# Two-layer modulated transformer with feed-forward and hybrid attention mixers

A Trainium2 kernel in Tile, and a series of changes to it. Each change is traced through the code, then its result is given.

Each of two layers runs a feed-forward block `ffn`, a mixer (`mix0` or `mix1`) and a second `ffn` over 512 tokens (256 from the output projections of `mix1` on), with the residual kept transposed in eight `xT` tiles. TensorE multiplies float32r operands that `split` cuts into a high and a low part, so `mm3` issues three products per block into PSUM banks: three slots under tag `mm` and five under tag `at`. `mods` computes shift, scale and gate vectors into the single tile `modT`, which `norm_half` and `residual` read as per-partition scalars. Weights arrive by DMA through `rawp` and `hsp`, while most activations, keys, queries and values share the `act` slots and mixer outputs the `ot` slots. No semaphore is written by hand: the framework orders instructions from the tile reads and writes it records, and a tile waits for a slot until an earlier tile of its tag is released.

## The inputs

The reference program's inputs, by name, type and shape:

~~~text
x: float32 [1, 256, 1024]
c: float32 [1, 1024]
ctx: float32 [1, 256, 1024]
c_ctx: float32 [1024]
w_mod: float32 [2, 1024, 9216]
b_mod: float32 [2, 9216]
ffn1_w_gate: float32 [2, 1024, 2816]
ffn1_w_up: float32 [2, 1024, 2816]
ffn1_w_down: float32 [2, 2816, 1024]
ffn2_w_gate: float32 [2, 1024, 2816]
ffn2_w_up: float32 [2, 1024, 2816]
ffn2_w_down: float32 [2, 2816, 1024]
ab_w_in: float32 [1, 1024, 2304]
ab_w_out: float32 [1, 1024, 1024]
a_q_norm: float32 [1, 64]
a_k_norm: float32 [1, 64]
a_sink: float32 [1, 8]
b_q_norm: float32 [1, 64]
b_k_norm: float32 [1, 64]
b_lambda_q1: float32 [1, 64]
b_lambda_k1: float32 [1, 64]
b_lambda_q2: float32 [1, 64]
b_lambda_k2: float32 [1, 64]
b_sub_norm: float32 [1, 128]
cd_w_in: float32 [1, 1024, 2592]
cd_w_out: float32 [1, 1024, 1024]
c_q_a_norm: float32 [1, 768]
c_kv_a_norm: float32 [1, 256]
c_w_uq: float32 [1, 768, 768]
c_w_ukv: float32 [1, 256, 1024]
c_q_nope_norm: float32 [1, 64]
c_q_rope_norm: float32 [1, 32]
c_k_nope_norm: float32 [1, 64]
c_k_rope_norm: float32 [1, 32]
d_q_norm: float32 [1, 64]
d_k_norm: float32 [1, 64]
d_rpb: float32 [1, 8, 15, 31]
~~~

## The kernel

This version passes the check below. Parts that the changes do not touch are left out, as marked.

~~~python
import math
from contextlib import ExitStack
import concourse.bass as bass
import concourse.tile as tile
from concourse import mybir
from concourse._compat import with_exitstack
F32 = mybir.dt.float32
R32 = mybir.dt.float32r
I32 = mybir.dt.int32
AF = mybir.ActivationFunctionType
ALU = mybir.AluOpType
AX = mybir.AxisListType
PSUM = bass.MemoryType.PSUM
P = 128
D = 1024
KC = 8
SEQ = 256
NTOK = 512
NF = 22
HD = 64
EPS = 1e-6
NEG = -1e30
HALF = (slice(0, 256), slice(256, 512))
LAM_INIT = 0.8 - 0.6 * math.exp(-0.3 * 0)
SHARED = {"gqn": "gaq", "gqr": "gak", "gkn": "gbq", "gkr": "gbk", "rqrc": "raqc",
          "rqrs": "raqs", "rkrc": "rakc", "rkrs": "raks", "krope": "rbqc", "cos32": "rbqs", "sin32": "rbkc",
          "cmask": "wmask"}
@with_exitstack
def tile_hybrid_dit(ctx: ExitStack, tc: tile.TileContext, I, out, dbg=None):
    nc = tc.nc
    V, S, T, Q = nc.vector, nc.scalar, nc.tensor, nc.sync
    cst = ctx.enter_context(tc.tile_pool(name="cst", bufs=1))
    xp = ctx.enter_context(tc.tile_pool(name="xp", bufs=8))
    hp = ctx.enter_context(tc.tile_pool(name="hp", bufs=8))
    rawp = ctx.enter_context(tc.tile_pool(name="rawp", bufs=3))
    hsp = ctx.enter_context(tc.tile_pool(name="hsp", bufs=4))
    wk = ctx.enter_context(tc.tile_pool(name="wk", bufs=4))
    prp = ctx.enter_context(tc.tile_pool(name="prp", bufs=6))
    small = ctx.enter_context(tc.tile_pool(name="small", bufs=4))
    actp = ctx.enter_context(tc.tile_pool(name="actp", bufs=12))
    otp = ctx.enter_context(tc.tile_pool(name="otp", bufs=4))
    ptp = ctx.enter_context(tc.tile_pool(name="ptp", bufs=4))
    psp = ctx.enter_context(tc.tile_pool(name="psp", bufs=3, space=PSUM))
    MAIN = ("mps", "gps", "dps", "ops", "pak", "paq", "pbk", "pbv", "pbq", "pckv", "pcq", "puq", "pukv",
            "pdk", "pdq", "pdv")
    def bank(name):
        if name.rstrip("01") in MAIN:
            return psp.tile([P, 512], F32, tag="mm", name=name)
        return psp.tile([P, 512], F32, tag="at", name=name, bufs=5)
    def w2(name):
        return wk.tile([P, 512], F32, tag="w2", name=name)
    def big(name):
        return actp.tile([P, 2, 512], R32, tag="act", name=name)
    def sml(n, name):
        return small.tile([P, n], F32, tag=f"s{n}", name=name)
    def mul(out_, a, b):
        V.tensor_tensor(out=out_, in0=a, in1=b, op=ALU.mult)
    def add(out_, a, b):
        V.tensor_tensor(out=out_, in0=a, in1=b, op=ALU.add)
    def split(h, l, src):
        S.activation(h, src, AF.Copy)
        V.tensor_tensor(out=l, in0=src, in1=h.bitcast(F32), op=ALU.subtract)
    def mm(ps, a, b, start, stop):
        T.matmul(ps, a, b, start=start, stop=stop)
    def mm3(ps, ah, al, bh, bl, start, stop):
        mm(ps, ah, bh, start, False)
        mm(ps, ah, bl, False, False)
        mm(ps, al, bh, False, stop)
    def rsqrt(dst, src, n, inv):
        xe, hi = sml(n, "xe"), sml(n, "hi")
        t = sml(n, "nt")
        V.tensor_scalar(out=xe, in0=src, scalar1=inv, scalar2=EPS, op0=ALU.mult, op1=ALU.add)
        V.tensor_scalar(out=hi.bitcast(I32), in0=xe.bitcast(I32), scalar1=1, scalar2=None,
                        op0=ALU.logical_shift_right)
        V.tensor_scalar(out=dst.bitcast(I32), in0=hi.bitcast(I32), scalar1=-1.0,
                        scalar2=float(0x5F3759DF), op0=ALU.mult, op1=ALU.add)
        for _ in range(3):
            V.scalar_tensor_tensor(out=t, in0=dst, scalar=-0.5, in1=dst, op0=ALU.mult, op1=ALU.mult)
            mul(t, t, xe)
            V.scalar_tensor_tensor(out=dst, in0=t, scalar=1.5, in1=dst, op0=ALU.add, op1=ALU.mult)
    def load_exp_tables():
        tc.keep_in_program_order(S.preload_act_table_set("natural_log_exp_and_others"))
    def rsqrt_act(dst, src, n, inv):
        xe, t = sml(n, "xe"), sml(n, "nt")
        V.tensor_scalar(out=xe, in0=src, scalar1=inv, scalar2=EPS, op0=ALU.mult, op1=ALU.add)
        S.activation(t, xe, AF.Ln)
        S.activation(dst, t, AF.Exp, scale=-0.5)
        V.scalar_tensor_tensor(out=t, in0=dst, scalar=-0.5, in1=dst, op0=ALU.mult, op1=ALU.mult)
        mul(t, t, xe)
        V.scalar_tensor_tensor(out=dst, in0=t, scalar=1.5, in1=dst, op0=ALU.add, op1=ALU.mult)
    def const(name, shape, src=None, dt=F32):
        t = cst.tile(shape, dt, tag=SHARED.get(name, name), name=name)
        if src is not None:
            Q.dma_start(out=t, in_=src)
        return t
    def bcast(src, n):
        return bass.AP(tensor=src.tensor, offset=src.offset, ap=[[0, P], [1, n]])
    cvec = const("cvec", [16, P])
    Q.dma_start(out=cvec[0:8], in_=I["c"].rearrange("o (k p) -> (o k) p", p=P))
    Q.dma_start(out=cvec[8:16], in_=I["c_ctx"].rearrange("(k p) -> k p", p=P))
    ident = const("ident", [P, P], I["k_ident"])
    ones = const("ones", [P, P])
    V.memset(ones, 1.0)
    cT = const("cT", [P, KC, 32])
    V.memset(cT, 0.0)
    bmod = const("bmod", [P, 256])
    V.memset(bmod, 0.0)
    modT = const("modT", [P, 2, 2, 9, KC])
    S.activation(cvec, cvec, AF.Silu)
    cps = bank("cps")
    T.transpose(cps[:, :16], cvec, ident[:16, :16])
    for v in range(2):
        V.tensor_copy(cT[:, :, v], cps[:, 8 * v:8 * v + 8])
    def mods(l, m):
        b = bmod
        for v in range(2):
            Q.dma_start(out=b.rearrange("(c r) f -> r c f", r=32)[v],
                        in_=I["b_mod"][l, m * D:(m + 1) * D].rearrange("(c f) -> c f", c=4))
        ps = bank("mps")
        for k in range(KC):
            raw = rawp.tile([P, 1024], F32, tag="raw", name="mraw")
            Q.dma_start(out=raw, in_=I["w_mod"][l, k * P:(k + 1) * P, m * D:(m + 1) * D])
            for c in range(4):
                T.matmul(ps[32 * c:32 * c + 32, :256], cT[:, k, :], raw[:, 256 * c:256 * c + 256],
                         start=(k == 0), stop=(k == KC - 1), tile_position=(0, 32 * c))
        st = w2("mst")[:, :256]
        add(st, ps[:, :256], b)
        pt = bank("mpt")
        for s in range(2):
            T.transpose(pt[:, s * P:(s + 1) * P], st[:, s * P:(s + 1) * P], ident)
        pv = pt[:, :256].rearrange("p (s c r) -> p c s r", s=2, r=32)
        for v in range(2):
            dst = modT[:, l, v, m, :].rearrange("p (c s) -> p c s", s=2)
            if m in (1, 4, 7):
                V.tensor_scalar(out=dst, in0=pv[:, :, :, v], scalar1=1.0, scalar2=None, op0=ALU.add)
            elif m in (2, 8):
                V.tensor_scalar(out=dst, in0=pv[:, :, :, v], scalar1=0.5, scalar2=None, op0=ALU.mult)
            else:
                V.tensor_copy(dst, pv[:, :, :, v])
    def wblock(parts, n):
        raw = rawp.tile([P, 1024], F32, tag="raw", name="raw")
        for dst, src in parts(raw):
            Q.dma_start(out=dst, in_=src)
        hs = hsp.tile([P, 2, 1024], R32, tag="hs", name="hs")
        split(hs[:, 0, :n], hs[:, 1, :n], raw[:, :n])
        return hs
    def wcols(w, k0, nk, c0, nw):
        src = w[k0 * P:(k0 + nk) * P, c0:c0 + nw].rearrange("(k p) f -> p k f", p=P)
        hs = wblock(lambda raw: [(raw[:, :nk * nw].rearrange("p (k f) -> p k f", k=nk), src)], nk * nw)
        return hs.rearrange("p s n -> p s n")[:, :, :nk * nw].rearrange("p s (k f) -> p s k f", k=nk)
    xT = [xp.tile([P, NTOK], F32, tag="xT", name=f"xT{k}") for k in range(KC)]
    ssum = const("ssum", [P, NTOK])
    hT = [None] * KC
    def residual(l, m, dc, ps, cols, final, only_lat=False):
        for v in range(2):
            a = max(cols.start, HALF[v].start)
            e = min(cols.stop, HALF[v].stop)
            if a >= e:
                continue
            V.scalar_tensor_tensor(out=xT[dc][:, a:e], in0=ps[:, a:e], scalar=modT[:, l, v, m, dc:dc + 1],
                                   in1=xT[dc][:, a:e], op0=ALU.mult, op1=ALU.add)
        if final:
            if dc == 0:
                S.activation(ssum[:, cols], xT[dc][:, cols], AF.Square)
            else:
                sq = w2("sq")
                S.activation(sq[:, cols], xT[dc][:, cols], AF.Square)
                add(ssum[:, cols], ssum[:, cols], sq[:, cols])
    def norm_half(l, m, v, rs=None):
        if m in (0, 3, 6) and v == 0:
            for k in range(KC):
                hT[k] = hp.tile([P, 2, NTOK], R32, tag="hT", name="hT")
        if rs is None:
            st = bank("nst")
            for b in range(2):
                tb = slice(HALF[v].start + b * P, HALF[v].start + (b + 1) * P)
                mm(st[:, b:b + 1], ssum[:, tb], ones[:, 0:1], True, True)
            rs = sml(2, "rs")
            (rsqrt if m == 0 else rsqrt_act)(rs, st[:, 0:2], 2, 1.0 / D)
        bc = bank("nbc")
        for b in range(2):
            dg = small.tile([P, P], F32, tag="dg", name="dg", bufs=2)
            V.tensor_scalar(out=dg, in0=ident, scalar1=rs[:, b:b + 1], scalar2=None, op0=ALU.mult)
            mm(bc[:, b * P:(b + 1) * P], ones, dg, True, True)
        for k in range(KC):
            t = prp.tile([P, 256], F32, tag="pr", name="nrm")
            sh = modT[:, l, v, m, k:k + 1]
            V.scalar_tensor_tensor(out=t, in0=xT[k][:, HALF[v]], scalar=modT[:, l, v, m + 1, k:k + 1],
                                   in1=bc[:, :256], op0=ALU.mult, op1=ALU.mult)
            S.activation(hT[k][:, 0, HALF[v]], t, AF.Identity, bias=sh)
            V.scalar_tensor_tensor(out=hT[k][:, 1, HALF[v]], in0=t, scalar=sh,
                                   in1=hT[k][:, 0, HALF[v]].bitcast(F32), op0=ALU.add, op1=ALU.subtract)
    def ffn(l, wg, wu, wd, m_gate, halves, after, hooks=()):
        ntok = 256 * len(halves)
        hooks = dict(hooks)
        def pair(fp, halved):
            tl = {}
            for nm, w in (("g", wg), ("u", wu)):
                ps2 = [bank(f"{nm}ps{i}") for i in range(2)]
                blks = [wcols(w, 4 * b, 4, 256 * fp, 256) for b in range(2)]
                tl[nm] = (ps2, blks)
            rng = [HALF[v] for v in halves] if halved else [slice(0, ntok)]
            for sl in rng:
                for nm in "gu":
                    ps2, blks = tl[nm]
                    for b in range(2):
                        for i in range(2):
                            for k in range(4):
                                kk = 4 * b + k
                                mm3(ps2[i][:, sl], blks[b][:, 0, k, P * i:P * i + P], blks[b][:, 1, k, P * i:P * i + P],
                                    hT[kk][:, 0, sl], hT[kk][:, 1, sl], kk == 0, kk == KC - 1)
            res = []
            for i in range(2):
                sg, af = w2("sg"), w2("af")
                fi = (f0 + 2 * fp + i) % 8
                pl, tg = {6: (ptp, "pt"), 7: (otp, "ot")}.get(fi, (actp, "act"))
                ah = pl.tile([P, 2, 512], R32, tag=tg, name="ah")
                S.activation(sg[:, :ntok], tl["g"][0][i][:, :ntok], AF.Silu)
                mul(af[:, :ntok], sg[:, :ntok], tl["u"][0][i][:, :ntok])
                split(ah[:, 0, :ntok], ah[:, 1, :ntok], af[:, :ntok])
                res.append(ah)
            return res
        f0 = 0
        for part, npair in enumerate((6, 5)):
            acts = []
            for fp in range(npair):
                acts += pair(f0 // 2 + fp, part == 0 and fp == 0)
                for h in hooks.get(f0 // 2 + fp, ()):
                    h()
            nf = 2 * npair
            last = part == 1
            for dp in range(4):
                blks = [wcols(wd, f0 + b, min(4, nf - b), 256 * dp, 256) for b in range(0, nf, 4)]
                ps2 = [bank(f"dps{i}") for i in range(2)]
                rng = [HALF[v] for v in halves] if last and dp == 3 and len(halves) > 1 else [slice(0, ntok)]
                for sl in rng:
                    for b in range(0, nf, 4):
                        for i in range(2):
                            for f in range(min(4, nf - b)):
                                mm3(ps2[i][:, sl], blks[b // 4][:, 0, f, P * i:P * i + P],
                                    blks[b // 4][:, 1, f, P * i:P * i + P],
                                    acts[b + f][:, 0, sl], acts[b + f][:, 1, sl], b + f == 0, b + f == nf - 1)
                    for i in range(2):
                        residual(l, m_gate, 2 * dp + i, ps2[i], sl, last and after is not None)
                        if last and after is None:
                            emit_out(2 * dp + i)
                    if last and dp == 3 and after is not None:
                        for v in halves:
                            if HALF[v].start >= sl.start and HALF[v].stop <= sl.stop:
                                after(v)
            f0 += nf
    outs = {}
    def emit_out(dc):
        if dc % 4 == 0:
            outs["t"] = [wk.tile([P, 512], F32, tag="w2", name=f"ot{b}") for b in range(2)]
        for b in range(2):
            pt = bank("otp")
            T.transpose(pt[:, :P], xT[dc][:, b * P:(b + 1) * P], ident)
            o = outs["t"][b][:, (dc % 4) * P:(dc % 4 + 1) * P]
            if b:
                S.copy(o, pt[:, :P])
            else:
                V.tensor_copy(o, pt[:, :P])
            if dc % 2 == 1:
                c0 = (dc % 4 - 1) * P
                Q.dma_start(out=out[b * P:(b + 1) * P, (dc - 1) * P:(dc + 1) * P],
                            in_=outs["t"][b][:, c0:c0 + 256])
    mods(0, 1)
    mods(0, 0)
    ss0 = const("ss0", [P, 4])
    xin = []
    for tb in range(4):
        t = actp.tile([P, D], F32, tag="act", name=f"xin{tb}")
        src = I["x"][0] if tb < 2 else I["ctx"][0]
        Q.dma_start(out=t, in_=src[(tb % 2) * P:(tb % 2 + 1) * P, :])
        xin.append(t)
        sqt = actp.tile([P, D], F32, tag="act", name=f"xsq{tb}")
        S.activation(sqt, t, AF.Square, accum_out=ss0[:, tb:tb + 1])
    rs0 = const("rs0", [P, 4])
    rsqrt(rs0, ss0, 4, 1.0 / D)
    for k in range(KC):
        ps = bank("xps")
        for tb in range(4):
            T.transpose(ps[:, tb * P:(tb + 1) * P], xin[tb][:, k * P:(k + 1) * P], ident)
        V.tensor_copy(xT[k], ps)
    for v in range(2):
        norm_half(0, 0, v, rs0[:, 2 * v:2 * v + 2])
    def dump(name, ap):
        if dbg is not None and name in dbg:
            Q.dma_start(out=dbg[name], in_=ap)
    def gains(name, src, n, scale=None):
        t = const(name, [P, n], bcast(src, n))
        if scale is not None:
            V.tensor_scalar(out=t, in0=t, scalar1=scale, scalar2=None, op0=ALU.mult)
        return t
    def swapped(ap, nf):
        v = ap.rearrange("p (a h f) -> p a h f", h=2, f=nf)
        return v[:, :, ::-1, :]
    def rope_tables(name, g, n, cos, sin):
        nf = n // 4
        ct, st = const(name + "c", [P, 2, n]), const(name + "s", [P, 2, n])
        for tb in range(2):
            mul(ct[:, tb, :], cos[:, tb, :], g)
            mul(st[:, tb, :].rearrange("p (a h f) -> p a h f", h=2, f=nf),
                sin[:, tb, :].rearrange("p (a h f) -> p a h f", h=2, f=nf), swapped(g, nf))
        return ct, st
    def proj_tok(ps, blks, v, src, nk, per):
        for b in range(2):
            tb = slice(HALF[v].start + b * P, HALF[v].start + (b + 1) * P)
            for kk in range(nk):
                blk = blks[kk // per]
                mm3(ps[:, b, :], src[kk][:, 0, tb], src[kk][:, 1, tb],
                    blk[:, 0, kk % per, :], blk[:, 1, kk % per, :], kk == 0, kk == nk - 1)
# ... lines 314 to 341 left out
    def to_rows(parts, v, dst_of, idm, swap_of=None):
        nh = parts.shape[2]
        spf = []
        for b in range(2):
            sp = prp.tile([P, nh, 2, HD], R32, tag="pr", name="sp")
# ... lines 347 to 359 left out
    def values(ps, v, dst):
        n = ps.shape[2]
        for b in range(2):
            d = dst[:, 2 * v + b].rearrange("p s (r n) -> p s r n", n=n)
            src = ps[:, b].rearrange("p (o n) -> p o n", o=1).to_broadcast([P, P // n, n])
            split(d[:, 0], d[:, 1], src)
    def soft(scores, nctx, sink=None, mask=None):
        nb = 4 if nctx else 2
        nm, den, rd = sml(4, "nm"), sml(4, "den"), sml(4, "rd")
        for i in range(2):
# ... lines 370 to 392 left out
    def scale_rows(pr, rd):
        for i, p in enumerate(pr):
            if i < 2:
                V.tensor_scalar(out=p, in0=p, scalar1=rd[:, i:i + 1], scalar2=None, op0=ALU.mult)
            else:
                for b in range(2):
                    V.tensor_scalar(out=p[:, 256 * b:256 * b + 256], in0=p[:, 256 * b:256 * b + 256],
                                    scalar1=rd[:, 2 + b:3 + b], scalar2=None, op0=ALU.mult)
    def pp2(name):
        return prp.tile([P, 512], F32, tag="pr", name=name)
    def trans_probs(pr, nctx, idm):
# ... lines 404 to 408 left out
        t = ptp.tile([P, 2, 512], R32, tag="pt", name="ptl")
        split(t[:, 0], t[:, 1], pt)
        res["l"] = t
        if nctx:
            for c in range(2):
# ... lines 414 to 419 left out
                t = ptp.tile([P, 2, 512], R32, tag="pt", name="ptc")
                split(t[:, 0], t[:, 1], pt)
                res[c] = t
        else:
# ... lines 424 to 428 left out
            t = ptp.tile([P, 2, 512], R32, tag="pt", name="ptc")
            split(t[:, 0], t[:, 1], pt)
            res["c"] = t
        return res
    def out_proj(l, w_blocks, ots, halves, final, after=None):
        ntok = 256 * len(halves)
        for dp in range(4):
            blk = w_blocks(dp)
            ps2 = [bank(f"ops{i}") for i in range(2)]
            rng = [HALF[v] for v in halves] if final and dp == 3 and len(halves) > 1 else [slice(0, ntok)]
            for sl in rng:
                for i in range(2):
                    for j in range(4):
                        mm3(ps2[i][:, sl], blk[:, 0, j, P * i:P * i + P], blk[:, 1, j, P * i:P * i + P],
                            ots[j][:, 0, sl], ots[j][:, 1, sl], j == 0, j == 3)
                for i in range(2):
                    residual(l, 5, 2 * dp + i, ps2[i], sl, final)
                if final and dp == 3:
                    for v in halves:
                        if HALF[v].start >= sl.start and HALF[v].stop <= sl.stop:
                            after(v)
    def block4(hs):
        return hs.rearrange("p s (k f) -> p s k f", k=4)
    def mix0():
# ... lines 453 to 478 left out
        def group(c0, nw=256):
            return [wcols(w_in, 4 * b, 4, c0, nw) for b in range(2)]
        def qk(src, v, nm, dst):
            g, rope = tabs[nm]
            head_norm(dst, src, src.shape[2], HD, g, rope if v == 0 else None)
        def heads(ps, nh):
            return ps.rearrange("p b (h e) -> p b h e", e=HD)
        kt = [big(f"akt{g}") for g in range(2)]
        va = [actp.tile([P, 4, 2, P], R32, tag="act", name=f"va{g}") for g in range(2)]
        blks = group(1024)
        for v in range(2):
            ps = bank("pak").rearrange("p (b n) -> p b n", b=2)
            proj_tok(ps, blks, v, hT, KC, 4)
            for g in range(2):
                values(ps[:, :, 128 + 64 * g:192 + 64 * g], v, va[g])
            tk = w2("tk")[:, :256].rearrange("p (b h e) -> p b h e", b=2, e=HD)
            qk(heads(ps[:, :, 0:128], 2), v, "ak", tk)
            to_rows(tk, v, lambda i, v=v: kt[2 * i][:, :, HALF[v]], ident, lambda i, v=v: kt[2 * i + 1][:, :, HALF[v]])
        qt = [big(f"aqt{j}") for j in range(4)]
        for g in range(2):
            blks = group(256 * g)
            for v in range(2):
                ps = bank("paq").rearrange("p (b n) -> p b n", b=2)
                proj_tok(ps, blks, v, hT, KC, 4)
                tk = w2("tk").rearrange("p (b h e) -> p b h e", b=2, e=HD)
                qk(heads(ps, 4), v, "aq", tk)
                to_rows(tk, v, lambda i, v=v, g=g: qt[2 * g + i][:, :, HALF[v]], ident)
        oa = []
        for j in range(4):
            o = otp.tile([P, 2, 512], R32, tag="ot", name="oa")
# ... lines 509 to 515 left out
                    mm(sc[qb], q, kt[1][:, g, :], False, True)
                    add(sc[qb][:, (1 - qb) * P:(2 - qb) * P], sc[qb][:, (1 - qb) * P:(2 - qb) * P], wmask[:, qb, :])
                cc = bank("ascc")
                for qb in range(2):
                    q = qt[j][:, x, 256 + qb * P:256 + (qb + 1) * P]
                    mm(cc[:, 256 * qb:256 * qb + 256], q, kt[0][:, g, 256:512], True, False)
                    mm(cc[:, 256 * qb:256 * qb + 256], q, kt[1][:, g, 256:512], False, True)
                sc.append(cc)
                pr, rd = soft(sc, True, (sinkt[:, hd:hd + 1], nsink[:, hd:hd + 1]))
                scale_rows(pr, rd)
                pt = trans_probs(pr, True, ident)
                po = bank("apo")
                for c in range(2):
                    mm3(po, va[g][:, 2 + c, 0], va[g][:, 2 + c, 1], pt[c][:, 0], pt[c][:, 1], c == 0, False)
                for c in range(2):
                    sl = slice(256 * c, 256 * c + 256)
                    mm3(po[:, 0:256], va[g][:, c, 0], va[g][:, c, 1], pt["l"][:, 0, sl], pt["l"][:, 1, sl], False, c == 1)
                r = slice(64 * x, 64 * x + 64)
                split(o[r, 0], o[r, 1], po[r])
        def wa(dp):
            return wcols(w_out, 0, 4, 256 * dp, 256)
        ob = [None] * 4
        for hp2 in range(2):
            kt = [big(f"bkt{m}") for m in range(4)]
            vb = [actp.tile([P, 4, 2, P], R32, tag="act", name=f"vb{i}") for i in range(2)]
            qt = [big(f"bqt{m}") for m in range(2)]
            blks = group(1280 + 256 * hp2)
            for v in range(2):
                ps = bank("pbk").rearrange("p (b n) -> p b n", b=2)
                proj_tok(ps, blks, v, hT, KC, 4)
                tk = w2("tk").rearrange("p (b h e) -> p b h e", b=2, e=HD)
                qk(heads(ps, 4), v, "bk", tk)
                to_rows(tk, v, lambda i, v=v: kt[2 * i][:, :, HALF[v]], ident, lambda i, v=v: kt[2 * i + 1][:, :, HALF[v]])
            blks = group(1792 + 256 * hp2)
            for v in range(2):
                ps = bank("pbv").rearrange("p (b n) -> p b n", b=2)
                proj_tok(ps, blks, v, hT, KC, 4)
                for i in range(2):
                    values(ps[:, :, P * i:P * i + P], v, vb[i])
            blks = group(512 + 256 * hp2)
            for v in range(2):
                ps = bank("pbq").rearrange("p (b n) -> p b n", b=2)
                proj_tok(ps, blks, v, hT, KC, 4)
                tk = w2("tk").rearrange("p (b h e) -> p b h e", b=2, e=HD)
                qk(heads(ps, 4), v, "bq", tk)
                to_rows(tk, v, lambda i, v=v: qt[i][:, :, HALF[v]], ident)
            if hp2 == 0:
                out_proj(0, wa, oa, (0, 1), False)
            for i in range(2):
                prs = []
                for m in range(2):
# ... lines 567 to 579 left out
                    if m == 0:
                        scale_rows(pr, rd)
                        prs = pr
                    else:
                        V.tensor_scalar(out=rd, in0=rd, scalar1=nlam, scalar2=None, op0=ALU.mult)
                        for x, p in enumerate(pr):
                            for b in range(1 if x < 2 else 2):
                                c = slice(0, 512) if x < 2 else slice(256 * b, 256 * b + 256)
                                V.scalar_tensor_tensor(out=prs[x][:, c], in0=p[:, c], scalar=rd[:, x + b:x + b + 1],
                                                       in1=prs[x][:, c], op0=ALU.mult, op1=ALU.add)
                pt = trans_probs(prs, True, ident)
                y = w2("by").rearrange("p (b e) -> p b e", b=4)
                for v in range(2):
                    po = bank("bpo").rearrange("p (b n) -> p b n", b=2)
                    for qb in range(2):
                        n = 4 if v == 0 else 2
                        idx = 0
                        for c in range(2):
# ... lines 598 to 607 left out
                                       idx == 0, idx == 2 * n - 1)
                                    idx += 1
                    hv = w2("hv")[:, :256].rearrange("p (b e) -> p b e", b=2)
                    S.activation(hv, po[:, :, P:2 * P], AF.Copy)
                    add(y[:, 2 * v:2 * v + 2], po[:, :, 0:P], hv)
                sq = w2("bsq").rearrange("p (b e) -> p b e", b=4)
                S.activation(sq, y, AF.Square)
                ss, rs = sml(4, "bss"), sml(4, "brs")
                V.tensor_reduce(out=ss, in_=sq, axis=AX.X, op=ALU.add)
                rsqrt_act(rs, ss, 4, 1.0 / P)
                mul(y, y, rs.rearrange("p (b o) -> p b o", o=1).to_broadcast([P, 4, P]))
                po = bank("bot")
                for b in range(4):
                    T.transpose(po[:, b * P:(b + 1) * P], y[:, b, :], ident)
                o = otp.tile([P, 2, 512], R32, tag="ot", name="ob")
                S.activation(o[:, 0], po, AF.Copy, scale=gsub)
                V.scalar_tensor_tensor(out=o[:, 1], in0=po, scalar=gsub, in1=o[:, 0].bitcast(F32),
                                       op0=ALU.mult, op1=ALU.subtract)
                ob[2 * hp2 + i] = o
        def wb(dp):
            return wcols(w_out, 4, 4, 256 * dp, 256)
        out_proj(0, wb, ob, (0, 1), True, lambda v: norm_half(0, 6, v))
    def mix1():
        w_in, w_out = I["cd_w_in"][0], I["cd_w_out"][0]
        w_uq, w_ukv = I["c_w_uq"][0], I["c_w_ukv"][0]
        cos32 = const("cos32", [P, 2, 32], I["k_cos32"].rearrange("(b p) e -> p b e", p=P))
        sin32 = const("sin32", [P, 2, 32], I["k_sin32"].rearrange("(b p) e -> p b e", p=P))
        cmask = const("cmask", [P, 64], I["k_cmask"])
        qs = 96 ** -0.5
        gqn = gains("gqn", I["c_q_nope_norm"][0], 64, qs)
        gqr = gains("gqr", I["c_q_rope_norm"][0], 32, qs)
        mul(gqn, gqn, gains("gkn", I["c_k_nope_norm"][0], 64))
        gkr = gains("gkr", I["c_k_rope_norm"][0], 32)
        tqr = rope_tables("rqr", gqr, 32, cos32, sin32)
        tkr = rope_tables("rkr", gkr, 32, cos32, sin32)
        gdq = gains("gdq", I["d_q_norm"][0], HD, 0.125)
        mul(gdq, gdq, gains("gdk", I["d_k_norm"][0], HD))
        gqa = const("gqa", [P, 6], I["c_q_a_norm"][0].rearrange("(k p) -> p k", p=P))
        gkva = const("gkva", [P, 2], I["c_kv_a_norm"][0].rearrange("(k p) -> p k", p=P))
        def group(c0, nw=256):
            return [wcols(w_in, 4 * b, 4, c0, nw) for b in range(2)]
        def heads(ps, d=HD):
            return ps.rearrange("p b (h e) -> p b h e", e=d)
        def ranked(dst, ps, n, rs):
            for b in range(2):
                V.tensor_scalar(out=dst[:, b, :], in0=ps[:, b, :], scalar1=rs[:, b:b + 1], scalar2=None, op0=ALU.mult)
        ckv = [None, None]
        krope = const("krope", [P, 2, 2, 32])
        for v in range(2):
            ckv[v] = actp.tile([P, 2, 288], F32, tag="act", name="ckv")
        blks = [wcols(w_in, 0, 3, 1280, 288), wcols(w_in, 3, 3, 1280, 288), wcols(w_in, 6, 2, 1280, 288)]
        ckvT = [big("ckvT0"), big("ckvT1")]
        for v in range(2):
            for b in range(2):
                ps = bank("pckv")[:, :288].rearrange("p (b n) -> p b n", b=1)
                tb = slice(HALF[v].start + b * P, HALF[v].start + (b + 1) * P)
                for kk in range(KC):
                    mm3(ps[:, 0, :], hT[kk][:, 0, tb], hT[kk][:, 1, tb], blks[kk // 3][:, 0, kk % 3, :],
                        blks[kk // 3][:, 1, kk % 3, :], kk == 0, kk == KC - 1)
                S.copy(ckv[v][:, b, :], ps[:, 0, :])
            ss, rs = sml(2, "kss"), sml(2, "krs")
# ... lines 669 to 672 left out
            head_norm(krope[:, v].rearrange("p b (h e) -> p b h e", h=1), ckv[v][:, :, 256:288].rearrange("p b (h e) -> p b h e", h=1),
                      1, 32, gkr, tkr if v == 0 else None)
            ranked(ckv[v][:, :, 0:256], ckv[v][:, :, 0:256], 256, rs)
            pt = bank("kvt")
# ... lines 677 to 684 left out
        cq = [actp.tile([P, 2, 384], F32, tag="act", name=f"cq{i}") for i in range(2)]
        ssq = const("ssq", [P, 2, 3])
        for gI in range(3):
            blks = group(256 * gI)
            ps = bank("pcq").rearrange("p (b n) -> p b n", b=2)
            proj_tok(ps, blks, 0, hT, KC, 4)
            sq = w2("cqs").rearrange("p (b n) -> p b n", b=2)
            S.activation(sq, ps, AF.Square)
# ... lines 693 to 710 left out
                k = 2 * i + x
                src, dst = pt[:, 256 * x:256 * x + 256], cqT[i][:, :, 256 * x:256 * x + 256]
                S.activation(dst[:, 0], src, AF.Copy, scale=gqa[:, k:k + 1])
                V.scalar_tensor_tensor(out=dst[:, 1], in0=src, scalar=gqa[:, k:k + 1], in1=dst[:, 0].bitcast(F32),
                                       op0=ALU.mult, op1=ALU.subtract)
        cqs = [cqT[k // 2][:, :, 256 * (k % 2):256 * (k % 2) + 256] for k in range(6)]
        def mini_soft(sc):
            pr, rd = soft(sc, False)
            scale_rows(pr, rd)
            return pr
        def pv(vt, pt, r, o):
            po = bank("cpo")[:, :256]
            for c in range(2):
                sl = slice(256 * c, 256 * c + 256)
                mm3(po, vt[:, 2 + c, 0], vt[:, 2 + c, 1], pt["c"][:, 0, sl], pt["c"][:, 1, sl], c == 0, False)
            for c in range(2):
                sl = slice(256 * c, 256 * c + 256)
                mm3(po, vt[:, c, 0], vt[:, c, 1], pt["l"][:, 0, sl], pt["l"][:, 1, sl], False, c == 1)
            split(o[r, 0, 0:256], o[r, 1, 0:256], po[r])
        oc = []
        for hg in range(2):
            qt = [big(f"cqt{i}") for i in range(2)]
            blks = [wcols(w_uq, 2 * b, 2, 384 * hg, 384) for b in range(3)]
            tq = [w2(f"tq{b}")[:, :384] for b in range(2)]
            psb = []
            for b in range(2):
                ps = bank("puq")[:, :384]
                tb = slice(b * P, (b + 1) * P)
                for kk in range(6):
                    mm3(ps, cqs[kk][:, 0, tb], cqs[kk][:, 1, tb], blks[kk // 2][:, 0, kk % 2, :],
                        blks[kk // 2][:, 1, kk % 2, :], kk == 0, kk == 5)
                raw = w2("uqr")[:, :384]
                S.copy(raw, ps)
                psb.append(raw)
            for b in range(2):
                rv = psb[b].rearrange("p (h e) -> p h e", e=96)
                tv = tq[b].rearrange("p (h e) -> p h e", e=96)
                head_norm1(tv[:, :, 0:64], rv[:, :, 0:64], 4, 64, gqn, None, b)
                head_norm1(tv[:, :, 64:96], rv[:, :, 64:96], 4, 32, gqr, tqr, b)
# ... lines 750 to 756 left out
            vt = [actp.tile([P, 4, 2, P], R32, tag="act", name=f"cvt{i}") for i in range(2)]
# ... lines 758 to 777 left out
            for i in range(2):
                o = otp.tile([P, 2, 512], R32, tag="ot", name="oc")
# ... lines 780 to 789 left out
        def wc(dp):
            return wcols(w_out, 0, 4, 256 * dp, 256)
        od = []
        for hg in range(2):
            kt = [big(f"dkt{m}") for m in range(4)]
            qt = [big(f"dqt{m}") for m in range(2)]
            vt = [actp.tile([P, 4, 2, P], R32, tag="act", name=f"dvt{i}") for i in range(2)]
            blks = group(1568 + 256 * hg)
            for v in range(2):
                ps = bank("pdk").rearrange("p (b n) -> p b n", b=2)
                proj_tok(ps, blks, v, hT, KC, 4)
                tk = w2("tk").rearrange("p (b h e) -> p b h e", b=2, e=HD)
                head_norm(tk, heads(ps), 4, HD, None, None)
                to_rows(tk, v, lambda i, v=v: kt[2 * i][:, :, HALF[v]], ident, lambda i, v=v: kt[2 * i + 1][:, :, HALF[v]])
            blks = group(768 + 256 * hg)
            ps = bank("pdq").rearrange("p (b n) -> p b n", b=2)
            proj_tok(ps, blks, 0, hT, KC, 4)
            tk = w2("tk").rearrange("p (b h e) -> p b h e", b=2, e=HD)
            head_norm(tk, heads(ps), 4, HD, gdq, None)
            to_rows(tk, 0, lambda i: qt[i].rearrange("p s n -> p (s n)").rearrange("p (x n) -> p x n", x=4)[:, 0:2, :], perm)
            blks = group(2080 + 256 * hg)
            for v in range(2):
                ps = bank("pdv").rearrange("p (b n) -> p b n", b=2)
                proj_tok(ps, blks, v, hT, KC, 4)
                for i in range(2):
                    values(ps[:, :, P * i:P * i + P], v, vt[i])
            if hg == 0:
                out_proj(1, wc, oc, (0,), False)
            for i in range(2):
                o = otp.tile([P, 2, 512], R32, tag="ot", name="od")
                od.append(o)
                for x in range(2):
# ... lines 822 to 840 left out
                    pv(vt[i], pt, slice(64 * x, 64 * x + 64), o)
        def wd(dp):
            return wcols(w_out, 4, 4, 256 * dp, 256)
        out_proj(1, wd, od, (0,), True, lambda v: norm_half(1, 6, v))
    def head_norm1(dst, src, nh, d, gain, rope, b):
        sq = w2("hsq")[:, :nh * d].rearrange("p (h e) -> p h e", e=d)
# ... lines 847 to 858 left out
        ct, st = rope
        nf = d // 4
        u = w2("hu")[:, :nh * d].rearrange("p (h e) -> p h e", e=d)
        mul(u, t, ct[:, b, :].rearrange("p (o e) -> p o e", o=1).to_broadcast([P, nh, d]))
        for x in range(2):
            o = dst.rearrange("p h (a x f) -> p h a x f", x=2, f=nf)[:, :, :, x]
            i0 = t.rearrange("p h (a x f) -> p h a x f", x=2, f=nf)[:, :, :, 1 - x]
            i1 = st[:, b].rearrange("p (o a x f) -> p o a x f", o=1, x=2, f=nf)[:, :, :, x]
            mul(o, i0, i1.to_broadcast([P, nh, 2, nf]))
        add(dst, dst, u)
    wmask = const("wmask", [P, 2, P], I["k_wmask"].rearrange("b p k -> p b k"))
    perm = const("perm", [P, P], I["k_perm"])
    stop = 9 if dbg is None else dbg["stop"]
    def probe():
        if dbg is not None:
            for k in range(KC):
                Q.dma_start(out=dbg[f"x{k}"], in_=xT[k])
    def w(l, n):
        return [I[f"ffn{n}_w_{x}"][l] for x in ("gate", "up", "down")]
    ffn(0, *w(0, 1), 2, (0, 1), lambda v: (load_exp_tables() if v == 0 else None, norm_half(0, 3, v)),
        {0: [lambda: mods(0, 2)], 2: [lambda: mods(0, 4)], 4: [lambda: mods(0, 3)], 6: [lambda: mods(0, 5)]})
    if stop == 0:
        return probe()
    mods(0, 7)
    mods(0, 6)
    mix0()
    if stop == 1:
        return probe()
    ffn(0, *w(0, 2), 8, (0, 1), lambda v: norm_half(1, 0, v),
        {0: [lambda: mods(0, 8)], 2: [lambda: mods(1, 1)], 4: [lambda: mods(1, 0)], 6: [lambda: mods(1, 2)]})
    if stop == 2:
        return probe()
    ffn(1, *w(1, 1), 2, (0, 1), lambda v: (load_exp_tables() if v == 0 else None, norm_half(1, 3, v)),
        {2: [lambda: mods(1, 4)], 4: [lambda: mods(1, 3)], 6: [lambda: mods(1, 5)]})
    if stop == 3:
        return probe()
    mods(1, 7)
    mods(1, 6)
    mods(1, 8)
    mix1()
    if stop == 4:
        return probe()
    ffn(1, *w(1, 2), 8, (0,), None)
def consts():
    import numpy as np
    c = {"k_ident": np.eye(P, dtype=np.float32)}
    t = np.arange(SEQ)
    for n in (64, 32):
        nf = n // 4
        inv = np.float32(10000.0) ** (-np.arange(nf, dtype=np.float32) / np.float32(nf))
        row, col = (t // 64).astype(np.float32), (t % 64).astype(np.float32)
        ang = np.stack([row[:, None] * inv, col[:, None] * inv], 1).astype(np.float32)
        cs, sn = np.cos(ang), np.sin(ang)
        c[f"k_cos{n}"] = np.ascontiguousarray(np.stack([cs, cs], 2).reshape(SEQ, n).astype(np.float32))
        c[f"k_sin{n}"] = np.ascontiguousarray(np.stack([-sn, sn], 2).reshape(SEQ, n).astype(np.float32))
    q, k = np.arange(P)[:, None], np.arange(P)[None, :]
    m0 = np.where(np.abs(q - (k + P)) <= 128, 0.0, NEG)
    m1 = np.where(np.abs(q + P - k) <= 128, 0.0, NEG)
    c["k_wmask"] = np.stack([m0, m1]).astype(np.float32)
    qc, kc = 63 - (np.arange(P) % 64)[:, None], np.arange(64)[None, :]
# ... lines 919 to 924 left out
_OUT = (SEQ, D)
def kernel(**inputs):
# ... lines 927 to 931 left out
    for name, value in list(inputs.items()) + list(consts().items()):
        a = _np.ascontiguousarray(value)
        arrays[f"in_{name}_dram"] = a
        aps[name] = nc.dram_tensor(f"in_{name}_dram", a.shape, mybir.dt.from_np(a.dtype), kind="ExternalInput").ap()
    out = nc.dram_tensor("out_0_dram", _OUT, F32, kind="ExternalOutput").ap()
# ... lines 937 to 941 left out
~~~

## The check

Each version is built for the chip and then run in the instruction-level simulator with its race detector on. The run must end, and the outputs must be finite and agree with the reference within bounds. A version can fail by a data race (a PSUM bank conflict among them), a semaphore race, a deadlock, NaN or inf, wrong values, a read of memory that it has not written, or a refusal by the build. The simulator fills memory that was never written with NaN and refuses most reads of bytes that still belong to an earlier tile. Tile gives a tile its slot at its first write; tiles of one tag take their slots in the order in which the code first writes them, while other ready work may be reordered; a deadlock over slots is found when the kernel is built.

## Change 1, to the kernel above

This one passes the check and is taken as given; some later changes start from it.

~~~diff
--- before.py
+++ after.py
@@ -37,7 +37,7 @@
     wk = ctx.enter_context(tc.tile_pool(name="wk", bufs=4))
     prp = ctx.enter_context(tc.tile_pool(name="prp", bufs=6))
     small = ctx.enter_context(tc.tile_pool(name="small", bufs=4))
-    actp = ctx.enter_context(tc.tile_pool(name="actp", bufs=12))
+    actp = ctx.enter_context(tc.tile_pool(name="actp", bufs=11))
     otp = ctx.enter_context(tc.tile_pool(name="otp", bufs=4))
     ptp = ctx.enter_context(tc.tile_pool(name="ptp", bufs=4))
     psp = ctx.enter_context(tc.tile_pool(name="psp", bufs=3, space=PSUM))
@@ -111,18 +111,21 @@
     T.transpose(cps[:, :16], cvec, ident[:16, :16])
     for v in range(2):
         V.tensor_copy(cT[:, :, v], cps[:, 8 * v:8 * v + 8])
-    def mods(l, m):
+    def mod_steps(l, m):
         b = bmod
         for v in range(2):
             Q.dma_start(out=b.rearrange("(c r) f -> r c f", r=32)[v],
                         in_=I["b_mod"][l, m * D:(m + 1) * D].rearrange("(c f) -> c f", c=4))
         ps = bank("mps")
         for k in range(KC):
-            raw = rawp.tile([P, 1024], F32, tag="raw", name="mraw")
-            Q.dma_start(out=raw, in_=I["w_mod"][l, k * P:(k + 1) * P, m * D:(m + 1) * D])
-            for c in range(4):
-                T.matmul(ps[32 * c:32 * c + 32, :256], cT[:, k, :], raw[:, 256 * c:256 * c + 256],
-                         start=(k == 0), stop=(k == KC - 1), tile_position=(0, 32 * c))
+            for h in range(2):
+                raw = rawp.tile([P, 512], F32, tag="mraw", name="mraw", bufs=2)
+                Q.dma_start(out=raw, in_=I["w_mod"][l, k * P:(k + 1) * P, m * D + 512 * h:m * D + 512 * h + 512])
+                for c in (2 * h, 2 * h + 1):
+                    T.matmul(ps[32 * c:32 * c + 32, :256], cT[:, k, :], raw[:, 256 * (c % 2):256 * (c % 2) + 256],
+                             start=(k == 0), stop=(k == KC - 1), tile_position=(0, 32 * c))
+            if k < KC - 1:
+                yield
         st = w2("mst")[:, :256]
         add(st, ps[:, :256], b)
         pt = bank("mpt")
@@ -137,6 +140,17 @@
                 V.tensor_scalar(out=dst, in0=pv[:, :, :, v], scalar1=0.5, scalar2=None, op0=ALU.mult)
             else:
                 V.tensor_copy(dst, pv[:, :, :, v])
+        yield
+    mod_queue = []
+    def queue_mods(l, *ms):
+        mod_queue.extend(mod_steps(l, m) for m in ms)
+    def pump(n):
+        while n and mod_queue:
+            try:
+                next(mod_queue[0])
+                n -= 1
+            except StopIteration:
+                mod_queue.pop(0)
     def wblock(parts, n):
         raw = rawp.tile([P, 1024], F32, tag="raw", name="raw")
         for dst, src in parts(raw):
@@ -190,9 +204,8 @@
             S.activation(hT[k][:, 0, HALF[v]], t, AF.Identity, bias=sh)
             V.scalar_tensor_tensor(out=hT[k][:, 1, HALF[v]], in0=t, scalar=sh,
                                    in1=hT[k][:, 0, HALF[v]].bitcast(F32), op0=ALU.add, op1=ALU.subtract)
-    def ffn(l, wg, wu, wd, m_gate, halves, after, hooks=()):
+    def ffn(l, wg, wu, wd, m_gate, halves, after, steps=0):
         ntok = 256 * len(halves)
-        hooks = dict(hooks)
         def pair(fp, halved):
             tl = {}
             for nm, w in (("g", wg), ("u", wu)):
@@ -204,6 +217,7 @@
                 for nm in "gu":
                     ps2, blks = tl[nm]
                     for b in range(2):
+                        pump(steps)
                         for i in range(2):
                             for k in range(4):
                                 kk = 4 * b + k
@@ -225,8 +239,6 @@
             acts = []
             for fp in range(npair):
                 acts += pair(f0 // 2 + fp, part == 0 and fp == 0)
-                for h in hooks.get(f0 // 2 + fp, ()):
-                    h()
             nf = 2 * npair
             last = part == 1
             for dp in range(4):
@@ -265,8 +277,8 @@
                 c0 = (dc % 4 - 1) * P
                 Q.dma_start(out=out[b * P:(b + 1) * P, (dc - 1) * P:(dc + 1) * P],
                             in_=outs["t"][b][:, c0:c0 + 256])
-    mods(0, 1)
-    mods(0, 0)
+    queue_mods(0, 1, 0)
+    pump(99)
     ss0 = const("ss0", [P, 4])
     xin = []
     for tb in range(4):
@@ -532,6 +544,7 @@
                     mm3(po[:, 0:256], va[g][:, c, 0], va[g][:, c, 1], pt["l"][:, 0, sl], pt["l"][:, 1, sl], False, c == 1)
                 r = slice(64 * x, 64 * x + 64)
                 split(o[r, 0], o[r, 1], po[r])
+                pump(4)
         def wa(dp):
             return wcols(w_out, 0, 4, 256 * dp, 256)
         ob = [None] * 4
@@ -624,6 +637,7 @@
                 V.scalar_tensor_tensor(out=o[:, 1], in0=po, scalar=gsub, in1=o[:, 0].bitcast(F32),
                                        op0=ALU.mult, op1=ALU.subtract)
                 ob[2 * hp2 + i] = o
+                pump(12)
         def wb(dp):
             return wcols(w_out, 4, 4, 256 * dp, 256)
         out_proj(0, wb, ob, (0, 1), True, lambda v: norm_half(0, 6, v))
@@ -727,6 +741,7 @@
                 sl = slice(256 * c, 256 * c + 256)
                 mm3(po, vt[:, c, 0], vt[:, c, 1], pt["l"][:, 0, sl], pt["l"][:, 1, sl], False, c == 1)
             split(o[r, 0, 0:256], o[r, 1, 0:256], po[r])
+            pump(2)
         oc = []
         for hg in range(2):
             qt = [big(f"cqt{i}") for i in range(2)]
@@ -875,27 +890,25 @@
                 Q.dma_start(out=dbg[f"x{k}"], in_=xT[k])
     def w(l, n):
         return [I[f"ffn{n}_w_{x}"][l] for x in ("gate", "up", "down")]
-    ffn(0, *w(0, 1), 2, (0, 1), lambda v: (load_exp_tables() if v == 0 else None, norm_half(0, 3, v)),
-        {0: [lambda: mods(0, 2)], 2: [lambda: mods(0, 4)], 4: [lambda: mods(0, 3)], 6: [lambda: mods(0, 5)]})
+    queue_mods(0, 2, 4, 3)
+    ffn(0, *w(0, 1), 2, (0, 1), lambda v: (load_exp_tables() if v == 0 else None, norm_half(0, 3, v)), 1)
     if stop == 0:
         return probe()
-    mods(0, 7)
-    mods(0, 6)
+    queue_mods(0, 5, 7, 6, 8)
+    queue_mods(1, 1, 0, 2, 4, 3, 5)
     mix0()
+    pump(99)
     if stop == 1:
         return probe()
-    ffn(0, *w(0, 2), 8, (0, 1), lambda v: norm_half(1, 0, v),
-        {0: [lambda: mods(0, 8)], 2: [lambda: mods(1, 1)], 4: [lambda: mods(1, 0)], 6: [lambda: mods(1, 2)]})
+    ffn(0, *w(0, 2), 8, (0, 1), lambda v: norm_half(1, 0, v))
     if stop == 2:
         return probe()
-    ffn(1, *w(1, 1), 2, (0, 1), lambda v: (load_exp_tables() if v == 0 else None, norm_half(1, 3, v)),
-        {2: [lambda: mods(1, 4)], 4: [lambda: mods(1, 3)], 6: [lambda: mods(1, 5)]})
+    ffn(1, *w(1, 1), 2, (0, 1), lambda v: (load_exp_tables() if v == 0 else None, norm_half(1, 3, v)))
     if stop == 3:
         return probe()
-    mods(1, 7)
-    mods(1, 6)
-    mods(1, 8)
+    queue_mods(1, 7, 6, 8)
     mix1()
+    pump(99)
     if stop == 4:
         return probe()
     ffn(1, *w(1, 2), 8, (0,), None)
~~~

## Change 2, on top of change 1

~~~diff
--- before.py
+++ after.py
@@ -217,7 +217,6 @@
                 for nm in "gu":
                     ps2, blks = tl[nm]
                     for b in range(2):
-                        pump(steps)
                         for i in range(2):
                             for k in range(4):
                                 kk = 4 * b + k
~~~

This change removes the `pump(steps)` call from the gate and up matmul loop in `ffn`, leaving the other `pump` calls as they were. Two things are to be checked: whether the `modT` entries that `residual` and `norm_half` read in and after the first `ffn` are written before those reads, and whether an `mps` bank left open between later `pump` calls leaves enough `mm` slots for `out_proj`.

`modT` comes from `const("modT", [P, 2, 2, 9, KC])` with no source and no `memset`, so only `mod_steps` fills it. The first `pump(99)` writes entries 1 and 0 of layer 0. `queue_mods(0, 2, 4, 3)` then queues three generators, and a generator runs no line until `next`. With `pump(steps)` gone, `ffn` holds no `pump` call; the next one is `pump(4)` in `mix0`. The first down projection, at `dp` 0 and `i` 0, calls `residual` with `m_gate` 2, and its `scalar_tensor_tensor` takes `modT[:, l, v, m, dc:dc + 1]`. Nothing has written that entry. `norm_half(0, 3, v)` would read entries 3 and 4 unwritten as well, but the `xT` it reads first passes through these `residual` calls.

`pump` advances only `mod_queue[0]`, so at most one `mps` bank is open. `out_proj` holds two `ops` banks, and 1 + 2 fits the three `mm` slots. The slots suffice; the gate read in `residual` comes before any write of entry 2.

Verdict: it reads memory that it has not written, or goes out of bounds.

Result: the version read memory that it had not written, or went out of bounds.

~~~text
RuntimeError: Attempt to read data for sbuf tensor modT_102 (id: 11) accessed memory that's uninitialized
~~~

## Change 3, on top of change 1

~~~diff
--- before.py
+++ after.py
@@ -227,7 +227,7 @@
             for i in range(2):
                 sg, af = w2("sg"), w2("af")
                 fi = (f0 + 2 * fp + i) % 8
-                pl, tg = {6: (ptp, "pt"), 7: (otp, "ot")}.get(fi, (actp, "act"))
+                pl, tg = {5: (otp, "ot"), 6: (ptp, "pt"), 7: (otp, "ot")}.get(fi, (actp, "act"))
                 ah = pl.tile([P, 2, 512], R32, tag=tg, name="ah")
                 S.activation(sg[:, :ntok], tl["g"][0][i][:, :ntok], AF.Silu)
                 mul(af[:, :ntok], sg[:, :ntok], tl["u"][0][i][:, :ntok])
~~~

This change allocates the FFN activation tiles whose index `fi` is 5 from `otp` under tag `ot` instead of from `actp` under tag `act`. Two things are to be checked: whether the four `otp` slots cover the `ah` tiles live at once in each part of `ffn`, and whether the `oa`, `ob`, `oc` and `od` tiles sharing that tag are released before those slots are needed.

The key is `fi = (f0 + 2 * fp + i) % 8`, and 5 and 7 now both select `otp`. Part 0 covers tiles 0 to 11, so tiles 5 and 7 take `ot`. Part 1 starts at `f0` 12 and covers 12 to 21, so 17 and 19 take it. Four slots hold either set. Across the parts that makes four tiles, as many as the slots; the last readers of tiles 5 and 7 are the `dp` 3 matmuls of part 0; they stand before part 1 and ask for no `ot` slot. The `ah` shape matches the other `ot` tiles, so the pool does not grow.

`oa`, `ob`, `oc` and `od` each take four slots. `out_proj(0, wa, oa, (0, 1), False)` reads `oa` before the loop that writes `ob`, and `out_proj(1, wc, oc, (0,), False)` reads `oc` before the loop that writes `od`. `ob` and `od` are last read by the closing `out_proj` of their mixer, ahead of the next `ffn`. Every wait for an `ot` slot ends on work earlier in the code.

Verdict: it passes the check.

Result: the version passed the check.

## Change 4, on top of change 3

~~~diff
--- before.py
+++ after.py
@@ -637,7 +637,6 @@
                 V.scalar_tensor_tensor(out=o[:, 1], in0=po, scalar=gsub, in1=o[:, 0].bitcast(F32),
                                        op0=ALU.mult, op1=ALU.subtract)
                 ob[2 * hp2 + i] = o
-                pump(12)
         def wb(dp):
             return wcols(w_out, 4, 4, 256 * dp, 256)
         out_proj(0, wb, ob, (0, 1), True, lambda v: norm_half(0, 6, v))
~~~

This change removes the `pump(12)` call that followed each `ob` tile in `mix0`, leaving the `pump(4)` calls in the earlier head loop and the `pump(99)` after `mix0`. Two things are to be checked: whether the layer 0 `modT` entries are written before `out_proj` and `norm_half(0, 6, v)` read them, and whether `pump(99)` finishes every layer 1 entry before its first reader.

`queue_mods(0, 5, 7, 6, 8)` stands in front of `queue_mods(1, 1, 0, 2, 4, 3, 5)`, and each entry takes eight steps: seven yields in the block loop and one after the `modT` writes. The `oa` loop fills 64 of 128 rows per head, two heads for each of four tiles, so `pump(4)` runs eight times and gives 32 steps. That completes entries 5, 7, 6 and 8 before the `hp2` loop. `out_proj` reads 5 through `residual`, `norm_half(0, 6, v)` reads 6 and 7, and the following `ffn` reads 8; all are written by then.

Six entries remain, 48 steps. `StopIteration` pops a generator without lowering `n`, so `pump(99)` empties the queue. They run one after another, and each `mps` bank is last read by `add(st, ps[:, :256], b)`, so one `mm` slot can serve them in turn. The first layer 1 reader is `norm_half(1, 0, v)`, called through `after` in the `ffn` that stands below `pump(99)`; the readers of entries 2 to 5 stand later still.

Verdict: it passes the check.

Result: the version passed the check.
